# A change to a kernel

A Trainium2 kernel in raw Bass. Each change is traced through the code before it is run; then its result is given, and at the end why.

## The inputs

From the reference program:

~~~python
D_MODEL = 1024
BATCH = 1
SEQ = 256
DEPTH = 2
CHUNK = 64
Q_BLOCK = 128
HEAD_DIM = 64
A_HEADS = 8
A_KV_HEADS = 2
A_WINDOW = 128
A_WINDOW_CHUNKS = A_WINDOW // CHUNK
B_HEADS = 8
FORGET_BIAS_INIT = 2.0
C_HEADS = D_MODEL // (2 * HEAD_DIM)
A_Q = A_HEADS * HEAD_DIM
A_KV = A_KV_HEADS * HEAD_DIM
B_W = B_HEADS * HEAD_DIM
EVEN_IN = A_Q + 2 * A_KV + 3 * B_W + B_HEADS
EVEN_MIX = A_Q + B_W
C_QK = 2 * C_HEADS * HEAD_DIM
C_V = C_HEADS * 2 * HEAD_DIM
ODD_IN = 2 * C_QK + C_V
D_FF = 2816
N_EXPERTS = 8
TOP_K = 2
D_FF_EXPERT = 3584
MOE_BLOCK = 256
N_EVEN = (DEPTH + 1) // 2
N_ODD = DEPTH // 2
ALPHA = (2.0 * DEPTH) ** 0.25
BETA = (8.0 * DEPTH) ** -0.25
LN_EPS = 1e-5
RMS_EPS = 1e-5
NEG_INF = -1e30
kernel_name = "hybrid_swa_fox_diffattn_moe_deepnorm"
_drawn_inputs = setup_inputs
def setup_inputs(seed: int = 0) -> dict:
    key = jax.random.key(seed)
    ks = iter(jax.random.split(key, 32))
    def nrm(shape, scale):
        return scale * jax.random.normal(next(ks), shape, jnp.float32)
    D = D_MODEL
    return {
        "x": nrm((BATCH, SEQ, D), 1.0),
        "e_w_in": nrm((N_EVEN, D, EVEN_IN), D ** -0.5),
        "e_b_forget": FORGET_BIAS_INIT + nrm((N_EVEN, B_HEADS), 0.1),
        "e_sinks": nrm((N_EVEN, A_HEADS), 0.5),
        "e_w_out": nrm((N_EVEN, EVEN_MIX, D), BETA * EVEN_MIX ** -0.5),
        "e_ln1_g": 1.0 + nrm((N_EVEN, D), 0.02),
        "e_ln1_b": nrm((N_EVEN, D), 0.02),
        "e_w_gate": nrm((N_EVEN, D, D_FF), D ** -0.5),
        "e_w_up": nrm((N_EVEN, D, D_FF), D ** -0.5),
        "e_w_down": nrm((N_EVEN, D_FF, D), BETA * D_FF ** -0.5),
        "e_ln2_g": 1.0 + nrm((N_EVEN, D), 0.02),
        "e_ln2_b": nrm((N_EVEN, D), 0.02),
        "o_w_in": nrm((N_ODD, D, ODD_IN), D ** -0.5),
        "o_lambda_q1": nrm((N_ODD, HEAD_DIM), 0.1),
        "o_lambda_k1": nrm((N_ODD, HEAD_DIM), 0.1),
        "o_lambda_q2": nrm((N_ODD, HEAD_DIM), 0.1),
        "o_lambda_k2": nrm((N_ODD, HEAD_DIM), 0.1),
        "o_subln_g": 1.0 + nrm((N_ODD, 2 * HEAD_DIM), 0.02),
        "o_w_out": nrm((N_ODD, C_V, D), BETA * C_V ** -0.5),
        "o_ln1_g": 1.0 + nrm((N_ODD, D), 0.02),
        "o_ln1_b": nrm((N_ODD, D), 0.02),
        "o_w_router": nrm((N_ODD, D, N_EXPERTS), D ** -0.5),
        "o_w_gate": nrm((N_ODD, N_EXPERTS, D, D_FF_EXPERT), D ** -0.5),
        "o_w_up": nrm((N_ODD, N_EXPERTS, D, D_FF_EXPERT), D ** -0.5),
        "o_w_down": nrm((N_ODD, N_EXPERTS, D_FF_EXPERT, D), BETA * D_FF_EXPERT ** -0.5),
        "o_ln2_g": 1.0 + nrm((N_ODD, D), 0.02),
        "o_ln2_b": nrm((N_ODD, D), 0.02),
    }
def setup_inputs(seed=0):
    import zlib
    import numpy as np
    out = dict(_drawn_inputs(seed))
    spreads = {}
    factors = {'e_b_forget': 64.0,
     'e_sinks': 8.0,
     'o_lambda_q1': 3.264,
     'o_lambda_k1': 5.007,
     'o_lambda_q2': 3.233,
     'o_lambda_k2': 4.407,
     'o_subln_g': 7.521,
     'o_ln2_g': 7.793,
     'o_ln2_b': 7.844}
    for name, (base, spread) in spreads.items():
        noise = np.random.default_rng([zlib.crc32(name.encode()), seed]).standard_normal(out[name].shape)
        drawn = base * np.exp(spread * noise) if base else spread * noise
        out[name] = __import__('jax').numpy.asarray(drawn.astype(out[name].dtype))
    for name, factor in factors.items():
        out[name] = (out[name] * factor).astype(out[name].dtype)
    return out
~~~

## The kernel

This version passes the check below. Parts that the changes do not touch are left out, as marked.

~~~python
from contextlib import ExitStack
import numpy as np
import concourse.bass as bass
from concourse import mybir
ALU = mybir.AluOpType
ACT = mybir.ActivationFunctionType
AX_X = mybir.AxisListType.X
F32 = mybir.dt.float32
F32R = mybir.dt.float32r
I32 = mybir.dt.int32
P = 128
D = 1024
TOK = 256
TB = TOK // P
KT = D // P
# ... lines 16 to 20 left out
N_EXP = 8
D_FFE = 3584
ALPHA = 4.0 ** 0.25
EPS = 1e-5
LAMBDA_INIT = 0.8 - 0.6 * float(np.exp(-0.3))
BIG = 3.0e38
UNIT = 2048
FC = D_FF // 256
EC = D_FFE // 512
U_IN_E, U_OUT, U_FFN, U_IN_O = 10, 4, 3 * FC, 12
K_OUT_E = U_IN_E
K_FFN = K_OUT_E + U_OUT
K_IN_O = K_FFN + U_FFN
K_OUT_O = K_IN_O + U_IN_O
N_DENSE = K_OUT_O + U_OUT
PER_EXP = 6 * EC
SPLIT_AHEAD = 3
# ... lines 38 to 53 left out
C_ID, C_TRI, C_QS, C_IOTA, C_REV, C_TOK, C_END = 0, 128, 384, 388, 516, 524, 526
BIAS_W = 384
B_A, B_B, B_C, B_END = 0, 384, 768, 1152
# ... lines 57 to 61 left out
WARM_START, WARM_FIRST, WARM_NORM, WARM_HEADS = 9, 26, 16, 8
WARM_ROUTE = (12, 16, 10)
# ... lines 64 to 80 left out
def trunk(nc, x_in, w_dense, w_moe, cst, bias_cst, vec_rows, sinks, b_forget, lam_rows, subln, w_router, out):
    with ExitStack() as ctx:
        def sb(name, shape, dt=F32):
            return ctx.enter_context(nc.sbuf_tensor(name, shape, dt))
        def sem(name):
            return ctx.enter_context(nc.semaphore(name))
        raw = sb("raw", [P, SLOTS * UNIT])
        whi = sb("whi", [P, SPLIT_AHEAD, UNIT], F32R)
        wlo = sb("wlo", [P, SPLIT_AHEAD, UNIT], F32R)
        x = sb("x", [P, TB, D])
        acc = sb("acc", [P, TB, D])
        xth = sb("xth", [P, KT, TOK], F32R)
        xtl = sb("xtl", [P, KT, TOK], F32R)
        hth = sb("hth", [P, 512], F32R)
        htl = sb("htl", [P, 512], F32R)
# ... lines 96 to 103 stand in the diff
        sm = sb("sm", [P, 4, 8])
        den = sb("den", [P, 2, 8])
        rec = sb("rec", [P, 2, 8])
        snk = sb("snk", [P, 3, 8])
        logf = sb("logf", [P, TB, 8])
        cumtok = sb("cumtok", [P, TB, 8])
        biasb = sb("biasb", [P, 8, BIAS_W])
        stats = sb("stats", [P, TB, 6])
        var = sb("var", [P, 2, 8])
        std = sb("std", [P, 2, 8])
        eps = sb("eps", [P, 1])
        lam = sb("lam", [P, 4])
        posm = sb("posm", [P, TB, 17])
        gates = sb("gates", [P, TB, 17])
# ... lines 118 to 124 stand in the diff
        qb = extra[:, 1536:2560].rearrange("p (b t) -> p b t", t=TOK)
        kb = extra[:, 2560:3584].rearrange("p (b t) -> p b t", t=TOK)
        ve = extra[:, 3584:4864].rearrange("p (t n) -> p t n", t=TB)
        fz = extra[:, 5376:5520].rearrange("p (i n) -> p i n", n=16)
        qo = extra[:, 0:2048].rearrange("p (b t) -> p b t", t=TOK)
        ko = extra[:, 2048:4096].rearrange("p (b t) -> p b t", t=TOK)
        vo = extra[:, 4096:6144].rearrange("p (t n) -> p t n", t=TB)
        S = [extra[:, 6144 + 2048 * i:8192 + 2048 * i].rearrange("p (h n) -> p h n", h=8) for i in range(2)]
        spare = biasb[:, :, :].rearrange("p h n -> p (h n)")
        xg = spare[:, 2048:3072]
        PT2 = [extra[:, 10240 + 2048 * i:12288 + 2048 * i].rearrange("p (k n) -> p k n", k=2) for i in range(2)]
        PT = 2 * PT2 + [None, PT2[0], None, PT2[1]]
        def hidden(c):
            if c < FC - 1:
                return hth[:, :], htl[:, :]
            return (t[:, 0:2, :].rearrange("p k n -> p (k n)") for t in (xth, xtl))
# ... lines 141 to 143 left out
        bias = work[:, 0:B_END]
        wr_raw = extra[:, 5712:5776].rearrange("p (k n) -> p k n", n=8)
# ... lines 146 to 162 left out
        r1 = [htmp[:, 256 + 2 * i:258 + 2 * i] for i in range(8)]
        ident = con[:, C_ID:C_ID + 128]
        tri = con[:, C_TRI:C_TRI + 128]
        ones = con[:, C_TRI + 128:C_TRI + 256]
        iota = con[:, C_IOTA:C_IOTA + 128]
        revidx = con[:, C_REV:C_REV + 8]
        ps = [ctx.enter_context(nc.psum_tensor(f"ps{i}", [P, 512], F32)) for i in range(8)]
# ... lines 170 to 178 left out
        src_rdy = sem("src_ready")
        xt_ps = sem("xt_in_psum")
        xth_rdy = sem("xth_ready")
        xtl_rdy = sem("xtl_ready")
# ... lines 183 to 200 left out
        added = sem("norm_input_ready")
        mean_rdy = sem("mean_ready")
# ... lines 203 to 206 left out
        f_silu = sem("ffn_silu")
        f_h = sem("ffn_hidden")
        f_hi = sem("ffn_hidden_hi")
        f_lo = sem("ffn_hidden_lo")
# ... lines 211 to 217 stand in the diff
        pos_ps = sem("positions_in_psum")
        flag_rdy = sem("flag_ready")
        m_silu = sem("expert_silu")
        m_h = sem("expert_hidden")
# ... lines 222 to 272 left out
        def yb(tb, n):
            return ps[4 + 2 * tb + n]
        block = ctx.enter_context(nc.Block())
        @block.sync
        def _(sp):
# ... lines 278 to 285 left out
            for m in range(SLOTS):
                if m < DENSE_SLOTS - 1:
                    sp.wait_ge(o_ps, 6)
                elif m == DENSE_SLOTS - 1:
                    for tb in range(TB):
                        sp.wait_ge(src_rdy, 7 + tb)
                        sp.dma_start(x_rows[tb * P:(tb + 1) * P, :], x[:, tb, :]).then_inc(xr_out, 16)
                else:
                    sp.wait_ge(lo_rdy, N_DENSE + m - 2 * DENSE_SLOTS + 1)
                load(w_moe[m], moe_slot(m)[0])
            with sp.Fori(0, N_EXP - 1) as e:
                for j in range(PER_EXP):
                    sp.wait_ge(lo_rdy, e * PER_EXP + (N_DENSE + j + 1))
                    load(w_moe[e * PER_EXP + (SLOTS + j)], moe_slot(SLOTS + j)[0])
            for m in range(SLOTS + (N_EXP - 1) * PER_EXP, N_MOE):
                sp.wait_ge(lo_rdy, N_DENSE + m - SLOTS + 1)
                load(w_moe[m], moe_slot(m)[0])
            def store(n):
                for tb in range(TB):
                    sp.wait_ge(src_rdy, 9 + 2 * n + tb)
                    sp.dma_start(out[0, tb * P:(tb + 1) * P, :], xo[:, tb, :]).then_inc(stored, 16)
            sp.wait_ge(flag_rdy, 1)
            more = sp.value_load(flag[0:1, 0:1], min_val=0, max_val=1)
            store(0)
            with sp.If(more > 0):
# ... lines 311 to 313 left out
                with sp.Fori(N_EXP, 2 * N_EXP - 1) as e:
                    for j in range(PER_EXP):
                        sp.wait_ge(lo_rdy, e * PER_EXP + (N_DENSE + j + 1))
                        load(w_moe[(e - N_EXP) * PER_EXP + (SLOTS + j)], moe_slot(SLOTS + j)[0])
                for m in range(SLOTS + (N_EXP - 1) * PER_EXP, N_PASS1):
                    sp.wait_ge(lo_rdy, N_DENSE + N_MOE + m - SLOTS + 1)
# ... lines 320 to 325 left out
        def _(pool):
# ... lines 327 to 332 left out
            pool.dma_start(bias, bias_cst).then_inc(tables_in, 16)
            pool.dma_start(wr_raw, w_router).then_inc(tables_in, 16)
# ... lines 335 to 337 left out
            def gather_rows(n):
                pool.wait_ge(ix_rdy, n)
                pool.wait_ge(ga_ps, n)
                pool.indirect_dma_start(out=xg, out_offset=None, in_=x_rows[:, :],
                                        in_offset=bass.IndirectOffsetOnAxis(ap=slot_tok[:, 0:1], axis=0),
                                        bounds_check=TOK - 1, oob_is_err=False).then_inc(ga_in, 16)
# ... lines 344 to 346 left out
            pool.wait_ge(lo_rdy, N_DENSE + N_MOE - SLOTS + 1)
            pool.dma_start(gb_last, vec_rows[3].partition_broadcast(P)).then_inc(gb_in, 16)
            pool.wait_ge(flag_rdy, 1)
            more = pool.value_load(flag[0:1, 0:1], min_val=0, max_val=1)
            with pool.If(more > 0):
                for n in range(N_EXP, 2 * N_EXP + 1):
                    gather_rows(n)
                pool.wait_ge(lo_rdy, N_DENSE + N_MOE + N_PASS1)
# ... lines 355 to 358 left out
        def _(pe):
            mm = pe.matmul
# ... lines 361 to 364 left out
            def keep_warm(n, bank, tile=ident):
                for _ in range(n):
                    mm(ps[bank][:, 0:P], tile, tile, start=True, stop=True)
            def turn(t, tiles=range(4)):
                src = acc if t in (1, 4) else x
                for j in tiles:
                    if j == 2 and t in (2, 3, 5):
                        keep_warm(WARM_NORM, 3)
                    if j % 2 == 0 and t == 4:
                        keep_warm(WARM_HEADS, 4 - 2 * j)
                    tb, half, bank = tile_of(t, j)
                    if t == 0:
                        pe.wait_ge(x_here[tb], 16)
                        pe.wait_ge(c_in, 16)
                    elif t == 1:
                        pe.wait_ge(o_ev, 2 * half + tb + 1)
                    else:
                        pe.wait_ge(src_rdy, 2 * (t - 2) + tb + 1)
                    for i in range(4):
                        kt = 4 * half + i
                        r = pe.transpose(ps[bank][:, i * P:(i + 1) * P], src[:, tb, kt * P:(kt + 1) * P], ident)
                    r.then_inc(xt_ps, 1)
                pe.wait_ge(xth_rdy, 4 * t + tiles[-1] + 1)
                pe.wait_ge(xtl_rdy, 4 * t + tiles[-1] + 1)
# ... lines 389 to 448 left out
            def cumulate():
# ... lines 450 to 452 left out
                mm(ps[6][:, 8:16], tri, logf[:, 1, :], start=False, stop=True).then_inc(cum_ps, 1)
# ... lines 454 to 461 left out
            def turn_probs(g):
                n = TR_BEFORE[g]
                for kt in range(GROUPS[g][1] + 1):
                    for half in range(2):
                        if n >= 2:
                            pe.wait_ge(pt_ev, n - 1)
                        if g < 4:
                            pe.wait_ge(e_rdy, 8 * g + 4 * half + 4)
                        else:
                            pe.wait_ge(combined, 4 * (g - 5) + 4 * half + 4)
# ... lines 472 to 514 left out
            def even_end():
# ... lines 516 to 519 left out
                pe.wait_ge(in_ev, U_IN_E)
# ... lines 521 to 568 left out
                else:
                    if what == "gate" and c >= 2:
                        pe.wait_ge(f_h, c - 1)
                    r = to_rows(k, (0 if what == "gate" else 2) + c % 2)
                    r.then_inc(w_used, 1)
# ... lines 574 to 599 stand in the diff
                    bank = ps[1 if kt < 4 else 3]
                    for tb in range(TB):
                        r = mm(bank[:, (kt % 4) * P:(kt % 4) * P + P], x[:, tb, kt * P:(kt + 1) * P],
                               ohot[:, tb, :], start=tb == 0, stop=tb == TB - 1)
                r.then_inc(ga_ps, 1)
            def find_rows(n):
                pe.wait_ge(oh_rdy, n + 1)
                pe.wait_ge(oht_rdy, n + 1)
                for tb in range(TB):
                    r = mm(ps[7][:, 256:257], ohot[:, tb, :], con[:, C_TOK + tb:C_TOK + tb + 1],
                           start=tb == 0, stop=tb == TB - 1)
                r.then_inc(ix_ps, 1)
            def turn_rows(n):
                pe.wait_ge(ga_in, n * 16)
                for kt in range(KT):
                    bank = ps[1 if kt < 4 else 3]
                    r = pe.transpose(bank[:, (kt % 4) * P:(kt % 4) * P + P], xg[:, kt * P:(kt + 1) * P], ident)
# ... lines 617 to 646 left out
            def expert(e, last=False):
# ... lines 648 to 659 left out
                for j, (what, c, half) in enumerate(EXP_ORDER):
                    if j == 0:
                        pe.wait_ge(ga_lo, e + 1)
                    pe.wait_ge(lo_rdy, e * PER_EXP + (N_DENSE + j + 1))
# ... lines 664 to 682 left out
                    else:
                        bank = ps[(0 if what == "gate" else 2) + c % 2]
                        h, l = as_half(whi, j), as_half(wlo, j)
                        for i in range(4):
                            kt = 4 * half + i
                            r = three(bank[:, :], xth[:, kt, 0:P], xtl[:, kt, 0:P], h[:, i, :], l[:, i, :],
                                      kt == 0, kt == KT - 1)
# ... lines 690 to 694 left out
                    if j == 5:
                        pe.wait_ge(sc_acc, e * 4 + 3)
                        for tb in range(TB):
                            r = pe.transpose(ps[7][:, tb * P:(tb + 1) * P], ohot[:, tb, :], ident)
# ... lines 699 to 701 left out
                    if (what, half) == ("gate", 1) and c:
                        hidden_t(c - 1)
                    if j == PER_EXP - 4:
                        hidden_t(EC - 1)
# ... lines 706 to 712 stand in the diff
            scatter_last(N_EXP, 1)
            pe.wait_ge(flag_rdy, 1)
            more = pe.value_load(flag[0:1, 0:1], min_val=0, max_val=1)
            with pe.If(more > 0):
                pe.wait_ge(tail_acc, 4)
                find_rows(N_EXP)
                turn_rows(N_EXP)
                with pe.Fori(N_EXP, 2 * N_EXP) as e:
                    expert(e)
                scatter_last(2 * N_EXP, 0)
                scatter_last(2 * N_EXP, 1)
# ... lines 724 to 726 left out
        def _(act):
            A = act.activation
            def hi(wait, used, j, slot):
# ... lines 730 to 732 left out
                A(unit(whi, j), raw[:, slot * UNIT:(slot + 1) * UNIT], ACT.Copy).then_inc(hi_rdy, 1)
            def split(k):
                s, n = dense_slot(k)
                hi(16 * n, k - SPLIT_AHEAD + 1 if k >= SPLIT_AHEAD else None, k, s)
            def splits(k):
                if k + 2 not in (K_FFN, K_IN_O, N_DENSE):
                    split(k + SPLIT_AHEAD)
            def turned(t, tiles=range(4)):
                for i in tiles:
                    tb, half, bank = tile_of(t, i)
                    act.wait_ge(xt_ps, 4 * t + i + 1)
                    A(xth[:, 4 * half:4 * half + 4, tb * P:(tb + 1) * P],
                      ps[bank][:, :].rearrange("p (k n) -> p k n", k=4), ACT.Copy).then_inc(xth_rdy, 1)
            chained = [0]
            def link(r):
                chained[0] += 1
                r.then_inc(act_self, 1)
# ... lines 750 to 764 stand in the diff
                link(A(spare[:, 1024:2048], acc[:, tb, :], ACT.Square, bias=st[:, 3:4], accum_out=st[:, 4:5]))
# ... lines 766 to 774 stand in the diff
            def exps(g):
                act.wait_ge(neg_rdy, g + 1)
                nk = P * (GROUPS[g][1] + 1)
                for h in range(8):
                    A(S[g % 2][:, h, 0:nk], S[g % 2][:, h, 0:nk], ACT.Exp, bias=negm[:, g % 2, h:h + 1],
                      accum_out=sm[:, g % 4, h:h + 1]).then_inc(e_rdy, 1)
                if GROUPS[g][0] == "A":
                    A(den[:, g % 2, :], den[:, g % 2, :], ACT.Exp).then_inc(snk_exp, 1)
            def probs_out(g):
# ... lines 784 to 786 left out
                for kt in range(GROUPS[g][1] + 1):
                    for half in range(2):
                        act.wait_ge(tr_ps, n + 1)
                        A(PT[g][:, kt, half * 512:(half + 1) * 512], ps[prob_banks(g)[half]][:, :],
                          ACT.Copy).then_inc(pt_ev, 1)
# ... lines 792 to 823 left out
            def evac_odd(i):
# ... lines 825 to 828 left out
                else:
                    blk = 4 * (i // 4) + 2 * (i % 2)
                    if i % 4 < 2:
                        for s in range(2):
                            r = A(qo[:, blk + s, :], b[:, s, :], ACT.Copy,
                                  scale=con[:, C_QS + (blk + s) % 4:C_QS + (blk + s) % 4 + 1])
# ... lines 835 to 844 left out
            for k in range(N_DENSE):
# ... lines 846 to 851 left out
                if K_FFN <= k < K_IN_O:
                    what, c = FFN_ORDER[k - K_FFN]
                    if what == "up":
# ... lines 855 to 857 left out
                        A(htmp[:, :], ps[c % 2][:, :], ACT.Silu).then_inc(f_silu, 1)
                    n = hidden_after(what, c)
                    if n is not None:
                        act.wait_ge(w_used, k + 1)
                        act.wait_ge(f_h, n + 1)
                        A(list(hidden(n))[0], htmp[:, :], ACT.Copy).then_inc(f_hi, 1)
                if k == K_IN_O - 1:
                    norm(k, 1, 3)
                if k == N_DENSE - 1:
                    norm(k, 2, 5)
                if k != U_IN_E - 1:
                    splits(k)
                if k < U_IN_E:
                    between(0, k)
                if K_IN_O <= k < K_OUT_O:
                    between(1, k - K_IN_O)
                if k == 1:
                    act.wait_ge(lam_v, 1)
                    A(lam[:, 0:2], lam[:, 0:2], ACT.Exp).then_inc(lam_s, 1)
                    act.wait_ge(fg_v, 1)
                    A(fz[:, 2, :], fz[:, 2, :], ACT.Exp, scale=-1.0).then_inc(fg_s, 1)
                    act.wait_ge(fg_v, 2)
# ... lines 880 to 886 stand in the diff
                    A(stats[:, 0, 5:6], eps[:, 0:1], ACT.Sqrt)
                    for tb in range(TB):
                        act.wait_ge(o_ps, VALUE_ORDER.index(5 + 2 * tb) + 1)
                        for h, o in enumerate(heads_in_psum(tb)):
                            r = A(spare[:, (8 * tb + h) * P:(8 * tb + h + 1) * P], o, ACT.Square,
                                  accum_out=var[:, tb, h:h + 1])
                        r.then_inc(sq_rdy, 1)
# ... lines 894 to 902 stand in the diff
                for q in range(2):
                    act.wait_ge(ga_ps, n + 1)
                    r = A(xth[:, 4 * q:4 * q + 4, 0:P], ps[1 + 2 * q][:, :].rearrange("p (k n) -> p k n", k=4), ACT.Copy)
                r.then_inc(ga_hi, 1)
            def gated(e, j, c):
                act.wait_ge(w_used, e * PER_EXP + (N_DENSE + j + 1))
                A(htmp[:, :], ps[c % 2][:, :], ACT.Silu).then_inc(m_silu, 1)
            def hidden_hi(e, c):
                act.wait_ge(m_tr, e * EC + (c + 1))
                A(expert_hidden_all(c)[0], ps[4][:, :].rearrange("p (k n) -> p k n", k=4), ACT.Copy).then_inc(m_hi, 1)
            def expert(e, last=False):
                for j, (what, c, half) in enumerate(EXP_ORDER):
                    s, n = moe_slot(j + SPLIT_AHEAD)
                    if (what, half, c) == ("up", 1, EC - 1):
# ... lines 917 to 919 left out
                    if j == PER_EXP - 1:
                        if last:
                            act.wait_ge(y_half, 1)
                            A(out_half(xth, 0), out_bank(0), ACT.Copy).then_inc(ye_rdy, 1)
                        act.wait_ge(w_used, e * PER_EXP + (N_DENSE + j + 1))
                        for nn in range(1 if last else 0, 2):
                            A(out_half(xth, nn), out_bank(nn), ACT.Copy).then_inc(ye_rdy, 1)
                    if j < PER_EXP - 3 or not last:
                        hi(e * (16 * (PER_EXP // SLOTS)) + 16 * n, e * PER_EXP + (N_DENSE + j + 1), j, s)
                    if j == 6:
                        act.wait_ge(oht_ps, e + 1)
                        A(ohot_t[:, :], ps[7][:, 0:256], ACT.Copy).then_inc(oht_rdy, 1)
                    if (what, half) == ("up", 1) and c < EC - 1:
                        gated(e, j, c)
                    if (what, half) == ("gate", 1) and c:
                        hidden_hi(e, c - 1)
                    if j == PER_EXP - 3 and not last:
                        gathered(e + 1)
# ... lines 938 to 944 stand in the diff
            for tb in range(TB):
                norm_root(3, tb)
            more = act.value_load(flag[0:1, 0:1], min_val=0, max_val=1)
            with act.If(more > 0):
# ... lines 949 to 955 stand in the diff
                A(stats[:, 1, 5:6], eps[:, 0:1], ACT.Sqrt)
                for tb in range(TB):
                    norm_root(4, tb)
            with act.Else():
                act.nop()
        @block.vector
        def _(dve):
            chained = [0]
            def link(r):
                chained[0] += 1
                r.then_inc(dve_self, 1)
                dve.wait_ge(dve_self, chained[0])
            def lo(count, j, slot):
                dve.wait_ge(hi_rdy, count)
                dve.tensor_tensor(unit(wlo, j), raw[:, slot * UNIT:(slot + 1) * UNIT],
                                  unit(whi, j).bitcast(F32), ALU.subtract).then_inc(lo_rdy, 1)
            def split(k):
                lo(k + 1, k, dense_slot(k)[0])
# ... lines 974 to 976 left out
            def turned(t, tiles=range(4)):
                for i in tiles:
                    tb, half, bank = tile_of(t, i)
                    part = (slice(None), slice(4 * half, 4 * half + 4), slice(tb * P, (tb + 1) * P))
                    dve.wait_ge(xth_rdy, 4 * t + i + 1)
                    dve.tensor_tensor(xtl[part], ps[bank][:, :].rearrange("p (k n) -> p k n", k=4),
                                      xth[part].bitcast(F32), ALU.subtract).then_inc(xtl_rdy, 1)
            def score_max(g):
# ... lines 985 to 989 left out
                for i, h in enumerate(SCORE_ORDER):
                    dve.wait_ge(s_ps, 4 * g + i // 2 + 1)
                    bank, c0 = score_at(h)
                    dve.tensor_tensor_reduce(
# ... lines 994 to 996 left out
                        scale=1.0 if kind == "B" else slope(h), scalar=-BIG,
                        op0=ALU.subtract if kind == "B" else ALU.add, op1=ALU.max,
                        accum_out=mx[:, g % 2, h:h + 1]).then_inc(s_max, 1)
                dve.wait_ge(s_max, 8 * g + 8)
                if kind == "A":
                    link(dve.scalar_tensor_tensor(out=negm[:, g % 2, :], in0=mx[:, g % 2, :], scalar=-1.0,
                                                  in1=snk[:, 1, :], op0=ALU.mult, op1=ALU.min))
                    dve.tensor_tensor(den[:, g % 2, :], snk[:, 0, :], negm[:, g % 2, :], ALU.add).then_inc(neg_rdy, 1)
                else:
                    dve.tensor_scalar(negm[:, g % 2, :], mx[:, g % 2, :], -1.0, None, ALU.mult).then_inc(neg_rdy, 1)
            def head_out(g):
# ... lines 1008 to 1016 left out
                dve.tensor_tensor(o.rearrange("p (h n) -> p h n", h=8),
                                  ps[OUT_BANKS[g][0]][:, :].rearrange("p (h n) -> p h n", h=8),
                                  r8.unsqueeze(2).to_broadcast([P, 8, DH]), ALU.mult).then_inc(o_ev, 1)
            def combine(g):
# ... lines 1021 to 1027 left out
                for h in range(8):
                    dve.scalar_tensor_tensor(out=S[0][:, h, 0:nk], in0=S[1][:, h, 0:nk], scalar=ratio[:, h:h + 1],
                                             in1=S[0][:, h, 0:nk], op0=ALU.mult, op1=ALU.add).then_inc(combined, 1)
                link(dve.reciprocal(rec[:, qblk, :], sm[:, g % 4 - 1, :]))
                dve.tensor_tensor(den[:, qblk, :], rec[:, qblk, :], rec[:, qblk, :], ALU.mult)
            def head_norm(qblk):
                dve.wait_ge(sq_rdy, qblk + 1)
                dve.tensor_tensor(var[:, qblk, :], var[:, qblk, :], den[:, qblk, :], ALU.mult).then_inc(var_rdy, 1)
            def head_norm_end(qblk):
# ... lines 1037 to 1043 left out
                r.then_inc(src_rdy, 1)
# ... lines 1045 to 1050 left out
            def even_end():
# ... lines 1052 to 1054 left out
                split(U_IN_E - 1 + SPLIT_AHEAD)
                head_out(3)
                turned(1, (2, 3))
            def odd_end():
                head_norm(0)
                head_norm_end(0)
                turned(4, (0, 1))
                split(K_OUT_O - 1 + SPLIT_AHEAD)
# ... lines 1063 to 1068 stand in the diff
                else:
                    dve.wait_ge(w_used, k + 1)
# ... lines 1071 to 1077 stand in the diff
                dve.wait_ge(mean_rdy, 2 * n + tb + 1)
                link(dve.scalar_tensor_tensor(out=x[:, tb, :], in0=acc[:, tb, :], scalar=stats[:, tb, 3:4],
                                              in1=gb[:, 0, :], op0=ALU.add, op1=ALU.mult))
                dve.wait_ge(std_rdy, roots + tb + 1)
                link(dve.reciprocal(std[:, tb, 0:1], std[:, tb, 0:1]))
                dve.scalar_tensor_tensor(out=x[:, tb, :], in0=x[:, tb, :], scalar=std[:, tb, 0:1],
                                         in1=gb[:, 1, :], op0=ALU.mult, op1=ALU.add).then_inc(src_rdy, 1)
            def norm(k, n, roots, t):
                norm_sum(k, n, 0)
                norm_end(n, 0, roots, gb_extra)
# ... lines 1088 to 1094 stand in the diff
            turned(0)
            split(0)
            split(1)
            split(2)
            for k in range(N_DENSE):
                if k < U_IN_E:
                    between(0, k)
                if K_IN_O <= k < K_OUT_O:
# ... lines 1103 to 1105 left out
                if K_FFN <= k < K_IN_O:
                    what, c = FFN_ORDER[k - K_FFN]
                    if what == "up":
                        dve.wait_ge(f_silu, c + 1)
                        dve.tensor_tensor(htmp[:, :], htmp[:, :], ps[2 + c % 2][:, :], ALU.mult).then_inc(f_h, 1)
                    n = hidden_after(what, c)
                    if n is not None:
                        h, l = hidden(n)
                        dve.wait_ge(f_hi, n + 1)
                        dve.tensor_tensor(l, htmp[:, :], h.bitcast(F32), ALU.subtract).then_inc(f_lo, 1)
                if k == K_IN_O - 1:
# ... lines 1117 to 1123 stand in the diff
                    link(dve.tensor_scalar(snk[:, 1, :], snk[:, 0, :], -1.0, None, ALU.mult))
                    link(dve.tensor_tensor_reduce(out=htmp[:, 0:DH], in0=lam_in[:, 0, :], in1=lam_in[:, 1, :], scale=1.0,
                                                  scalar=0.0, op0=ALU.mult, op1=ALU.add, accum_out=lam[:, 0:1]))
                    dve.tensor_tensor_reduce(out=htmp[:, DH:2 * DH], in0=lam_in[:, 2, :], in1=lam_in2, scale=1.0,
                                             scalar=0.0, op0=ALU.mult, op1=ALU.add, accum_out=lam[:, 1:2]).then_inc(lam_v, 1)
                    dve.wait_ge(lam_s, 1)
                    link(dve.tensor_tensor(lam[:, 2:3], lam[:, 1:2], lam[:, 0:1], ALU.subtract))
                    link(dve.tensor_scalar(lam[:, 3:4], lam[:, 2:3], -LAMBDA_INIT, None, ALU.add))
                    link(dve.tensor_scalar(sub_g, sub_g, 1.0 - LAMBDA_INIT, None, ALU.mult))
                    dve.wait_ge(in_ev, 1)
                    for tb in range(TB):
                        link(dve.tensor_tensor(fz[:, 1, 8 * tb:8 * tb + 8], fz[:, 0, 8 * tb:8 * tb + 8],
                                               snk[:, 2, :], ALU.add))
                    dve.scalar_tensor_tensor(out=fz[:, 2, :], in0=fz[:, 1, :], scalar=-1.0, in1=fz[:, 1, :],
                                             op0=ALU.mult, op1=ALU.max).then_inc(fg_v, 1)
                    dve.wait_ge(fg_s, 1)
                    dve.tensor_scalar(fz[:, 3, :], fz[:, 2, :], 1.0, None, ALU.add).then_inc(fg_v, 1)
# ... lines 1141 to 1149 left out
                    dve.tensor_tensor(logf[:, :, :], fz[:, 8, :].rearrange("p (t n) -> p t n", t=TB),
                                      fz[:, 7, :].rearrange("p (t n) -> p t n", t=TB), ALU.subtract).then_inc(fg_v, 1)
                if k == 3:
# ... lines 1153 to 1155 left out
                    for h in range(8):
                        dve.wait_ge(cum_ps, 2 + h // 2)
                        for b in range(TB):
                            c = slice(P * b, P * b + P * (b + 1))
                            r = dve.scalar_tensor_tensor(
                                out=biasb[:, h, c], in0=ps[h // 2][:, (h % 2) * 256:(h % 2) * 256 + P * (b + 1)],
                                scalar=cumtok[:, b, h:h + 1], in1=bias[:, B_B + P * b:B_B + P * b + P * (b + 1)],
                                op0=ALU.subtract, op1=ALU.subtract)
# ... lines 1164 to 1170 stand in the diff
                    combine(5)
                if k == K_IN_O + 10:
                    combine(7)
                if k == K_OUT_O - 1:
                    odd_end()
            lg, eq, cand, oh1, lg2, oh2, g1o, g2o, chosen, pos = (rt[i] for i in (0, 1, 2, 3, 4, 5, 6, 7, 10, 11))
            rev_b = revidx.unsqueeze(1).to_broadcast([P, TB, 8])
            def over(a):
                return a.unsqueeze(2).to_broadcast([P, TB, 8])
            def pick_top(src, m, k1, oh):
                link(dve.tensor_reduce(m, src, AX_X, ALU.max))
                link(dve.tensor_tensor(eq, src, over(m), ALU.is_equal))
# ... lines 1183 to 1215 stand in the diff
                    r = dve.tensor_tensor(out_half(xtl, nn), out_bank(nn), out_half(xth, nn).bitcast(F32), ALU.subtract)
                    if nn == 1:
                        r.then_inc(yl_rdy, 1)
                    elif last:
                        r.then_inc(y_first, 1)
                        scattered_last(N_EXP, 0)
            def one_hot(n, e):
                for tb in range(TB):
                    r = dve.tensor_scalar(ohot[:, tb, :], iota, posm[:, tb, bass.ds(e, 1)], None, ALU.is_equal)
                r.then_inc(oh_rdy, 1)
            def gathered(n):
                dve.wait_ge(ga_hi, n + 1)
                for q in range(2):
                    part = (slice(None), slice(4 * q, 4 * q + 4), slice(0, P))
                    r = dve.tensor_tensor(xtl[part], ps[1 + 2 * q][:, :].rearrange("p (k n) -> p k n", k=4),
                                          xth[part].bitcast(F32), ALU.subtract)
                r.then_inc(ga_lo, 1)
            def scattered(n, tb):
                for nn in range(2):
# ... lines 1235 to 1237 left out
                    dve.scalar_tensor_tensor(out=o, in0=ps[7 if i % 2 == 0 else 4][:, :],
                                             scalar=gates[:, tb, bass.ds(n, 1)], in1=o,
                                             op0=ALU.mult, op1=ALU.add).then_inc(sc_acc, 1)
            def scattered_last(n, nn):
                for tb in range(TB):
                    o = acc[:, tb, nn * 512:(nn + 1) * 512]
                    dve.wait_ge(tail_ps, 4 * (n // N_EXP - 1) + 2 * nn + tb + 1)
                    dve.scalar_tensor_tensor(out=o, in0=ps[TAIL_BANKS[2 * nn + tb]][:, :],
                                             scalar=gates[:, tb, n:n + 1], in1=o, op0=ALU.mult, op1=ALU.add,
                                             accum_out=stats[:, tb, nn:nn + 1]).then_inc(tail_acc, 1)
            def gated(e, c):
                dve.wait_ge(m_silu, e * EC + (c + 1))
                dve.tensor_tensor(htmp[:, :], htmp[:, :], ps[2 + c % 2][:, :], ALU.mult).then_inc(m_h, 1)
            def hidden_lo(e, c):
                dve.wait_ge(m_hi, e * EC + (c + 1))
                h, l = expert_hidden_all(c)
                dve.tensor_tensor(l, ps[4][:, :].rearrange("p (k n) -> p k n", k=4), h.bitcast(F32),
                                  ALU.subtract).then_inc(m_lo, 1)
            def expert(e, last=False):
                for j, (what, c, half) in enumerate(EXP_ORDER):
# ... lines 1258 to 1267 left out
                    if j < PER_EXP - 3 or not last:
                        lo(e * PER_EXP + (N_DENSE + j + SPLIT_AHEAD + 1), j, moe_slot(j + SPLIT_AHEAD)[0])
                    if (what, half) == ("up", 1) and c < EC - 1:
# ... lines 1271 to 1275 left out
                        dve.wait_ge(ix_ps, e + 1)
                        dve.tensor_copy(slot_tok[:, :], ps[7][:, 256:257]).then_inc(ix_rdy, 1)
                    if (what, half) == ("gate", 1) and c:
                        hidden_lo(e, c - 1)
# ... lines 1280 to 1295 stand in the diff
                                                 in1=gb_last[:, 0, :], op0=ALU.add, op1=ALU.mult)
                link(r)
                for tb in range(TB):
                    dve.wait_ge(std_rdy, 2 * n + 2 + tb + 1)
                    link(dve.reciprocal(std[:, tb, 0:1], std[:, tb, 0:1]))
                    dve.scalar_tensor_tensor(out=xo[:, tb, :], in0=xo[:, tb, :], scalar=std[:, tb, 0:1],
                                             in1=gb_last[:, 1, :], op0=ALU.mult, op1=ALU.add).then_inc(src_rdy, 1)
            with dve.Fori(0, N_EXP - 1) as e:
                expert(e)
            expert(N_EXP - 1, True)
            scattered_last(N_EXP, 1)
            last_norm(3)
            dve.wait_ge(flag_rdy, 1)
            more = dve.value_load(flag[0:1, 0:1], min_val=0, max_val=1)
            with dve.If(more > 0):
                link(dve.memset(gates[:, :, N_EXP:N_EXP + 1], 0.0))
                dve.wait_ge(oht_ps, N_EXP)
                one_hot(N_EXP, N_EXP)
                dve.wait_ge(ix_ps, N_EXP)
# ... lines 1315 to 1367 left out
        for j, (what, c, half) in enumerate(EXP_ORDER):
# ... lines 1369 to 1405 left out
~~~

## The check

Each version is built for the chip and then run in the instruction-level simulator with its race detector on. The run must end, and the outputs must be finite and agree with the reference within bounds. A version can fail by a data race, a semaphore race, a deadlock, NaN or inf, wrong values, a read of memory that it has not written, or a refusal by the build. The simulator fills memory that was never written with NaN and refuses most reads of bytes that still belong to an earlier tile.

## Change 1, to the kernel above

~~~diff
--- before.py
+++ after.py
@@ -96,8 +96,8 @@
         htmp = sb("htmp", [P, 512])
         work = sb("work", [P, 1280])
         con = sb("con", [P, C_END])
-        wrh = sb("wrh", [P, KT, N_EXP], F32R)
-        wrl = sb("wrl", [P, KT, N_EXP], F32R)
+        wrt = sb("wrt", [P, KT, 2 * N_EXP], F32R)
+        wrh, wrl = wrt[:, :, 0:N_EXP], wrt[:, :, N_EXP:2 * N_EXP]
         ohot_t = sb("ohot_t", [P, TOK], F32R)
         mx = sb("mx", [P, 2, 8])
         negm = sb("negm", [P, 2, 8])
@@ -118,7 +118,6 @@
         flag = sb("flag", [1, 1], I32)
         slot_tok = sb("slot_tok", [P, 1], I32)
         x_rows = nc.dram_tensor("x_rows", (TOK, D), F32, kind="Internal").ap()
-        lgt = biasb[0:8, 0, 0:TOK]
         extra = raw[:, DENSE_SLOTS * UNIT:]
         qa = extra[:, 0:1024].rearrange("p (b t) -> p b t", t=TOK)
         ka = extra[:, 1024:1536].rearrange("p (b t) -> p b t", t=TOK)
@@ -211,7 +210,7 @@
         wr_h = sem("router_hi")
         wr_l = sem("router_lo")
         lg_ps = sem("logits_in_psum")
-        lgt_rdy = sem("logits_t_ready")
+        acc_rdy = sem("scaled_x_ready")
         top_v = sem("top2_diff")
         top_s = sem("top2_exp")
         sel_rdy = sem("choice_ready")
@@ -574,26 +573,39 @@
             turn(3)
             project(K_IN_O, 8 * [None] + 4 * [256])
             odd_end()
-            turn(5)
+            def logits(tb, t):
+                for kt in range(KT):
+                    r = mm(ps[4 + tb][:, 0:16], t[:, kt, tb * P:(tb + 1) * P], wrt[:, kt, :],
+                           start=t is xth and kt == 0, stop=t is xtl and kt == KT - 1)
+                return r
+            def turn_router(tb):
+                pe.wait_ge(src_rdy, 6 + tb + 1)
+                for half in range(2):
+                    for i in range(4):
+                        kt = 4 * half + i
+                        r = pe.transpose(ps[2 * tb + half][:, i * P:(i + 1) * P], x[:, tb, kt * P:(kt + 1) * P], ident)
+                    r.then_inc(xt_ps, 1)
             pe.wait_ge(wr_l, 1)
-            for kt in range(KT):
-                for i, (a, b) in enumerate(((wrh, xth), (wrh, xtl), (wrl, xth), (wrl, xtl))):
-                    r = mm(ps[0][0:8, 0:TOK], a[:, kt, :], b[:, kt, :],
-                           start=kt == 0 and i == 0, stop=kt == KT - 1 and i == 3)
-            r.then_inc(lg_ps, 1)
-            pe.wait_ge(lgt_rdy, 1)
-            for tb in range(TB):
-                r = pe.transpose(ps[2][:, tb * 8:tb * 8 + 8], lgt[:, tb * P:(tb + 1) * P], ident[0:8, 0:8])
-            r.then_inc(lg_ps, 1)
-            keep_warm(WARM_ROUTE[0], 5)
+            turn_router(0)
+            pe.wait_ge(xth_rdy, 4 * 5 + 2)
+            logits(0, xth)
+            keep_warm(WARM_NORM, 7)
+            turn_router(1)
+            pe.wait_ge(xtl_rdy, 4 * 5 + 2)
+            logits(0, xtl).then_inc(lg_ps, 1)
+            pe.wait_ge(xth_rdy, 4 * 5 + 4)
+            logits(1, xth)
+            pe.wait_ge(xtl_rdy, 4 * 5 + 4)
+            logits(1, xtl).then_inc(lg_ps, 1)
+            keep_warm(WARM_ROUTE[0], 7)
             pe.wait_ge(sel_rdy, 1)
             chosen = rt[10]
-            mm(ps[1][:, 0:8], tri, chosen[:, 0, :], start=True, stop=True)
-            mm(ps[1][:, 8:16], ones, chosen[:, 0, :], start=True, stop=False)
-            mm(ps[1][:, 8:16], tri, chosen[:, 1, :], start=False, stop=True)
-            mm(ps[1][0:1, 16:24], ones[:, 0:1], chosen[:, 0, :], start=True, stop=False)
-            mm(ps[1][0:1, 16:24], ones[:, 0:1], chosen[:, 1, :], start=False, stop=True).then_inc(pos_ps, 1)
-            keep_warm(WARM_ROUTE[1], 5)
+            mm(ps[6][:, 0:8], tri, chosen[:, 0, :], start=True, stop=True)
+            mm(ps[6][:, 8:16], ones, chosen[:, 0, :], start=True, stop=False)
+            mm(ps[6][:, 8:16], tri, chosen[:, 1, :], start=False, stop=True)
+            mm(ps[6][0:1, 16:24], ones[:, 0:1], chosen[:, 0, :], start=True, stop=False)
+            mm(ps[6][0:1, 16:24], ones[:, 0:1], chosen[:, 1, :], start=False, stop=True).then_inc(pos_ps, 1)
+            keep_warm(WARM_ROUTE[1], 7)
             def gather(n):
                 pe.wait_ge(oh_rdy, n + 1)
                 for kt in range(KT):
@@ -706,7 +718,7 @@
                     if j == PER_EXP - 3 and not last:
                         turn_rows(e + 1)
             gather(0)
-            keep_warm(WARM_ROUTE[2], 5)
+            keep_warm(WARM_ROUTE[2], 7)
             with pe.Fori(0, N_EXP - 1) as e:
                 expert(e)
             expert(N_EXP - 1, True)
@@ -750,15 +762,6 @@
                 act.wait_ge(act_self, chained[0])
             def root(i, v, n):
                 A(std[:, i, 0:v.shape[1]], v, ACT.Sqrt, bias=eps[:, 0:1], scale=1.0 / n).then_inc(std_rdy, 1)
-            def norm_mean(n, tb):
-                st = stats[:, tb, :]
-                for h in range(2):
-                    act.wait_ge(added, 4 * n + 2 * tb + h + 1)
-                    r = A(spare[:, h * 512:(h + 1) * 512], acc[:, tb, h * 512:(h + 1) * 512], ACT.Copy,
-                          accum_out=st[:, h:h + 1])
-                link(r)
-                link(A(st[:, 2:3], st[:, 1:2], ACT.Copy, scale=-1.0 / D))
-                A(st[:, 3:4], st[:, 0:1], ACT.Identity, bias=st[:, 2:3], scale=-1.0 / D).then_inc(mean_rdy, 1)
             def norm_root(n, tb):
                 st = stats[:, tb, :]
                 act.wait_ge(mean_rdy, 2 * n + tb + 1)
@@ -766,9 +769,7 @@
                 root(tb, st[:, 4:5], D)
             def norm(k, n, t):
                 A(stats[:, 0, 5:6], eps[:, 0:1], ACT.Sqrt)
-                norm_mean(n, 0)
                 norm_root(n, 0)
-                norm_mean(n, 1)
                 norm_root(n, 1)
                 turned(t)
                 split(k - 1 + SPLIT_AHEAD)
@@ -880,7 +881,7 @@
                     A(fz[:, 4, :], fz[:, 3, :], ACT.Ln).then_inc(fg_s, 1)
                 if k == 3:
                     act.wait_ge(tables_in, 2 * 16)
-                    A(wrh[:, :, :], wr_raw, ACT.Copy).then_inc(wr_h, 1)
+                    A(wrh, wr_raw, ACT.Copy).then_inc(wr_h, 1)
                 if k == U_IN_E - 1:
                     even_end()
                 if k == K_OUT_O - 1:
@@ -894,9 +895,11 @@
                         act.wait_ge(var_rdy, tb + 1)
                         root(tb, var[:, tb, :], P)
                         turned(4, (2 * tb, 2 * tb + 1))
+            act.wait_ge(src_rdy, 8)
+            A(acc[:, :, :], x[:, :, :], ACT.Copy, scale=ALPHA).then_inc(acc_rdy, 1)
             act.wait_ge(top_v, 1)
             A(r1[3], r1[2], ACT.Exp).then_inc(top_s, 1)
-            act.wait_ge(flag_rdy, 1)
+            act.wait_ge(lg_ps, 2)
             A(xth[:, :, P:TOK], iota.unsqueeze(1).to_broadcast([P, 8, P]), ACT.Copy, scale=0.0).then_inc(ye_rdy, 1)
             A(ohot_t[:, :], con[:, 0:256], ACT.Copy, scale=0.0).then_inc(oht_rdy, 1)
             def gathered(n):
@@ -938,7 +941,7 @@
                     if j == PER_EXP - 3 and last:
                         A(stats[:, 1, 5:6], eps[:, 0:1], ACT.Sqrt)
             gathered(0)
-            A(r1[3], r1[3], ACT.Silu)
+            A(stats[:, 1, 5:6], eps[:, 0:1], ACT.Silu)
             with act.Fori(0, N_EXP - 1) as e:
                 expert(e)
             expert(N_EXP - 1, True)
@@ -949,7 +952,7 @@
                 for j in range(SPLIT_AHEAD):
                     s, n = moe_slot(N_MOE + j)
                     hi(16 * n, N_DENSE + N_MOE + j - SPLIT_AHEAD + 1, j, s)
-                A(r1[3], r1[3], ACT.Silu)
+                A(stats[:, 1, 5:6], eps[:, 0:1], ACT.Silu)
                 gathered(N_EXP)
                 with act.Fori(N_EXP, 2 * N_EXP) as e:
                     expert(e)
@@ -1063,6 +1066,9 @@
                 head_norm(1)
                 head_norm_end(1)
                 turned(4, (2, 3))
+            def negated_mean(tb):
+                dve.tensor_scalar(stats[:, tb, 3:4], stats[:, tb, 0:1], stats[:, tb, 1:2], -1.0 / D,
+                                  ALU.add, ALU.mult).then_inc(mean_rdy, 1)
             def norm_sum(k, n, tb):
                 if tb == 0:
                     dve.wait_ge(sum_rdy, n + 1)
@@ -1071,7 +1077,10 @@
                 for h in range(2):
                     c = slice(h * 512, h * 512 + 512)
                     dve.scalar_tensor_tensor(out=acc[:, tb, c], in0=x[:, tb, c], scalar=ALPHA,
-                                             in1=yb(tb, h)[:, :], op0=ALU.mult, op1=ALU.add).then_inc(added, 1)
+                                             in1=yb(tb, h)[:, :], op0=ALU.mult, op1=ALU.add,
+                                             accum_out=stats[:, tb, h:h + 1]).then_inc(added, 1)
+                dve.wait_ge(added, 4 * n + 2 * tb + 2)
+                negated_mean(tb)
             def norm_end(n, tb, roots, gb):
                 if tb == 0:
                     dve.wait_ge(gb_in, 16 * (n + 1))
@@ -1088,7 +1097,8 @@
                 norm_sum(k, n, 1)
                 norm_end(n, 1, roots, gb_extra)
                 turned(t)
-                split(k - 1 + SPLIT_AHEAD)
+                if k < N_DENSE - 1:
+                    split(k - 1 + SPLIT_AHEAD)
             dve.memset(htmp[:, 0:P], 0.0).then_inc(zeroed, 1)
             link(dve.memset(eps[:, :], EPS))
             dve.wait_ge(c_in, 16)
@@ -1117,7 +1127,7 @@
                     norm(k, 1, 2, 3)
                 if k == N_DENSE - 1:
                     norm(k, 2, 6, 5)
-                if k not in (U_IN_E - 1, K_OUT_O - 1):
+                if k not in (U_IN_E - 1, K_OUT_O - 1, N_DENSE - 1):
                     splits(k)
                 if k == 1:
                     dve.wait_ge(small_in, 5 * 16)
@@ -1164,7 +1174,7 @@
                     r.then_inc(bb_rdy, 1)
                     dve.wait_ge(bb_rdy, 1)
                     dve.wait_ge(wr_h, 1)
-                    dve.tensor_tensor(wrl[:, :, :], wr_raw, wrh[:, :, :].bitcast(F32), ALU.subtract).then_inc(wr_l, 1)
+                    dve.tensor_tensor(wrl, wr_raw, wrh.bitcast(F32), ALU.subtract).then_inc(wr_l, 1)
                 if k == U_IN_E - 1:
                     even_end()
                 if k == K_IN_O + 8:
@@ -1183,33 +1193,20 @@
                 link(dve.tensor_tensor(cand, eq, rev_b, ALU.mult))
                 link(dve.tensor_reduce(k1, cand, AX_X, ALU.max))
                 link(dve.tensor_tensor(oh, cand, over(k1), ALU.is_equal))
-            dve.wait_ge(lg_ps, 1)
-            dve.tensor_copy(lgt[:, :], ps[0][0:8, 0:TOK]).then_inc(lgt_rdy, 1)
-            dve.wait_ge(lg_ps, 2)
-            link(dve.tensor_copy(lg, ps[2][:, 0:16].rearrange("p (t n) -> p t n", t=TB)))
+            for tb in range(TB):
+                dve.wait_ge(lg_ps, tb + 1)
+                r = dve.tensor_reduce(lg[:, tb, :], ps[4 + tb][:, 0:16].rearrange("p (i n) -> p n i", i=2), AX_X, ALU.add)
+            link(r)
             pick_top(lg, r1[0], r1[4], oh1)
             link(dve.scalar_tensor_tensor(out=lg2, in0=oh1, scalar=-BIG, in1=lg, op0=ALU.mult, op1=ALU.add))
             pick_top(lg2, r1[1], r1[5], oh2)
-            link(dve.tensor_tensor(r1[2], r1[1], r1[0], ALU.subtract))
             dve.tensor_tensor(chosen, oh1, oh2, ALU.add).then_inc(sel_rdy, 1)
-            link(dve.memset(gates[:, :, 0:1], 0.0))
-            dve.memset(posm[:, :, 16:17], -1.0).then_inc(top_v, 1)
-            dve.wait_ge(top_s, 1)
-            link(dve.tensor_scalar(r1[6], r1[3], 1.0, None, ALU.add))
-            link(dve.reciprocal(r1[6], r1[6]))
-            link(dve.tensor_tensor(r1[7], r1[3], r1[6], ALU.mult))
-            link(dve.tensor_tensor(g1o, oh1, over(r1[6]), ALU.mult))
-            link(dve.tensor_tensor(g2o, oh2, over(r1[7]), ALU.mult))
-            link(dve.tensor_tensor(gates[:, :, 1:9], g1o, g2o, ALU.add))
-            link(dve.tensor_copy(gates[:, :, 9:17], gates[:, :, 1:9]))
+            dve.tensor_tensor(r1[2], r1[1], r1[0], ALU.subtract).then_inc(top_v, 1)
+            dve.memset(gates[:, :, 0:1], 0.0)
+            dve.memset(posm[:, :, 16:17], -1.0)
             dve.wait_ge(pos_ps, 1)
-            link(dve.tensor_tensor(pos, ps[1][:, 0:16].rearrange("p (t n) -> p t n", t=TB), chosen, ALU.mult))
+            link(dve.tensor_tensor(pos, ps[6][:, 0:16].rearrange("p (t n) -> p t n", t=TB), chosen, ALU.mult))
             link(dve.tensor_scalar(posm[:, :, 0:8], pos, -1.0, None, ALU.add))
-            link(dve.tensor_scalar(posm[:, :, 8:16], pos, -1.0 - P, None, ALU.add))
-            link(dve.tensor_reduce(r1[4][0:1, 0:1], ps[1][0:1, 16:24], AX_X, ALU.max))
-            link(dve.tensor_scalar(r1[4][0:1, 0:1], r1[4][0:1, 0:1], float(P), None, ALU.is_gt))
-            dve.tensor_copy(flag[:, :], r1[4][0:1, 0:1]).then_inc(flag_rdy, 1)
-            link(dve.tensor_scalar(acc[:, :, :], x[:, :, :], ALPHA, None, ALU.mult))
             def expert_out_lo(n, last):
                 for nn in range(2):
                     dve.wait_ge(ye_rdy, 2 * n + (nn + 2))
@@ -1280,16 +1277,30 @@
                     if j == PER_EXP - 3 and not last:
                         gathered(e + 1)
             one_hot(0, 0)
+            split(N_DENSE - 2 + SPLIT_AHEAD)
+            link(dve.tensor_scalar(posm[:, :, 8:16], pos, -1.0 - P, None, ALU.add))
+            dve.wait_ge(top_s, 1)
+            link(dve.tensor_scalar(r1[6], r1[3], 1.0, None, ALU.add))
+            link(dve.reciprocal(r1[6], r1[6]))
+            link(dve.tensor_tensor(r1[7], r1[3], r1[6], ALU.mult))
+            link(dve.tensor_tensor(g1o, oh1, over(r1[6]), ALU.mult))
+            link(dve.tensor_tensor(g2o, oh2, over(r1[7]), ALU.mult))
+            gathered(0)
             dve.wait_ge(ye_rdy, 1)
             dve.tensor_scalar(xtl[:, :, P:TOK], iota.unsqueeze(1).to_broadcast([P, 8, P]), 0.0, None,
                               ALU.mult).then_inc(yl_rdy, 1)
-            gathered(0)
+            split(N_DENSE - 1 + SPLIT_AHEAD)
+            link(dve.tensor_tensor(gates[:, :, 1:9], g1o, g2o, ALU.add))
+            link(dve.tensor_copy(gates[:, :, 9:17], gates[:, :, 1:9]))
+            link(dve.tensor_reduce(r1[4][0:1, 0:1], ps[6][0:1, 16:24], AX_X, ALU.max))
+            link(dve.tensor_scalar(r1[4][0:1, 0:1], r1[4][0:1, 0:1], float(P), None, ALU.is_gt))
+            dve.tensor_copy(flag[:, :], r1[4][0:1, 0:1]).then_inc(flag_rdy, 1)
+            dve.wait_ge(acc_rdy, 1)
             def last_norm(n):
                 dve.wait_ge(gb_in, 16 * (n + 1))
                 for tb in range(TB):
                     dve.wait_ge(tail_acc, 4 * (n - 2) - 1 + tb)
-                    dve.tensor_scalar(stats[:, tb, 3:4], stats[:, tb, 0:1], stats[:, tb, 1:2], -1.0 / D,
-                                      ALU.add, ALU.mult).then_inc(mean_rdy, 1)
+                    negated_mean(tb)
                 for tb in range(TB):
                     dve.wait_ge(mean_rdy, 2 * n + tb + 1)
                     r = dve.scalar_tensor_tensor(out=xo[:, tb, :], in0=acc[:, tb, :], scalar=stats[:, tb, 3:4],
~~~

### Trace

**Step 1. The hunks in order.**
- `wrh`, `wrl` become halves of one F32R tile `wrt` [P, 8, 16]; the bytes are the same.
- `lgt` (bytes of `biasb`) goes, and `lgt_rdy` becomes `acc_rdy`.
- PE: `turn(5)` becomes `turn_router(tb)` plus `logits` into `ps[4]`, `ps[5]`. Positions move from `ps[1]` to `ps[6]`, and warm-up matmuls move to `ps[7]`.
- ACT: `norm_mean` goes; `acc = ALPHA*x` arrives, signalled by `acc_rdy`; the `flag_rdy` wait becomes `lg_ps` 2; the dummy Silu writes `stats[:, 1, 5:6]`.
- DVE: `negated_mean` and `accum_out` in `norm_sum`; two splits move past `one_hot(0, 0)`; routing is reordered; the gate and flag work comes after `gathered(0)`.

**Step 2. Router weights.** ACT writes `wrh` and signals `wr_h`. DVE waits on it, writes `wrl` and signals `wr_l`, and PE waits on `wr_l` before any logits. Both halves of all 16 columns are therefore written first. The layout is `[hi 8 | lo 8]`, so `"p (i n) -> p n i"` with i=2 adds hi and lo for each expert. Summed over `xth` and `xtl`, this gives the same four products as the old loop. The reduce reads [P, 8, 2] of PSUM and writes [P, 8] of `lg` in SBUF: one PSUM input, legal.

**Step 3. The accumulating norm.** `norm_sum` writes `stats[:, tb, 0:1]` and `[1:2]` by `accum_out`, the form `scattered_last` uses. `added` rises by 2 per tb, so n=0: 2, 4; n=1: 6, 8; n=2: 10, 12. The wait `4*n + 2*tb + 2` gives exactly these, so `negated_mean` reads landed sums. Its result is (s0+s1)·(−1/D), the former value. `mean_rdy` reaches 2n+tb+1 for n=0..2, then 7 and 8 from `last_norm`. All increments now come from DVE, so no wait has two sources. ACT's `norm_root` needs `acc`, and `mean_rdy` comes after the `added` wait for both halves.

**Step 4. Does `keep_warm(WARM_NORM, 7)` destroy `yb(1, 1)` = `ps[7]` before DVE has added it?** `src_rdy` 7 alone does not protect it: DVE's `norm` runs `norm_sum(k, n, 1)` after `norm_end(n, 0)`. PE however also waits `xth_rdy` 4·5+2 = 22 first. ACT reaches `turned(5)` only after `norm_root(2, 1)`, which opens with `act.wait_ge(mean_rdy, 2 * n + tb + 1)` = 6. DVE gives 6 in `negated_mean(1)`, after waiting `added` 12, so `ps[6]` and `ps[7]` have been read. The chain DVE, ACT, PE orders the overwrite.

**Step 5. Other PSUM banks.** `logits(0, xth)` writes `ps[4]`, whose reads finished before `src_rdy` 7. `logits(1, ...)` writes `ps[5]`, read in the same `norm_sum(…, 0)`. The group in `ps[4]` stays open while PE writes banks 7, 2 and 3; the Trainium skill's PSUM page has `first_mm` clear only the bank it writes, so the partial sum survives. DVE reads `ps[4]` after `lg_ps` 1, while PE is on 5 and 7. It reads `ps[5]` after `lg_ps` 2, while PE is on 7 and 6. The position reads of `ps[6]` follow `pos_ps`; PE then warms 7 and gathers into 1 and 3.

**Step 6. The late read `ps[6][0:1, 16:24]`, after `gathered(0)`: can an expert's output reach bank 6 first?** `expert(0)` units wait `lo_rdy` N_DENSE+j+1. Before the read DVE has issued counts up to N_DENSE+3, so j=0..2 can run. j=3 needs N_DENSE+4, which comes from DVE's `lo` inside `expert(0)`, after the flag write. A "down" unit needs a hidden chunk, which needs two gate and two up halves, so it cannot come before j=4. Closed, with the exact `EXP_ORDER` left out.

**Step 7. `turn_router` against `turned(5)`.** `xt_ps` gains two per tb: 21, 22, then 23, 24, matching the waits `4*t + i + 1`. Its banks are `2*tb + half`; `tile_of` is left out, so the bank match cannot be shown. The old loop warmed bank 3 before tile 2, which is consistent with it. ACT's tiles 0 and 1 need only 21 and 22, so PE waiting on 22 before `turn_router(1)` makes no cycle.

**Step 8. Overwriting `xth` and `xtl`.** ACT zeroes `xth[:, :, P:TOK]` after `lg_ps` 2. By then `logits(1, xtl)` is done, which itself waited `xtl_rdy` 24, so DVE's subtraction has also read `xth`. DVE zeroes `xtl[:, :, P:TOK]` after `ye_rdy` 1, behind the same point. `gathered(0)` follows `ga_ps`, later in PE's order.

**Step 9. The moved splits.** `splits(N_DENSE-3)` gives index N_DENSE. The excluded k=N_DENSE−2 leaves N_DENSE+1 to `norm`, and k=N_DENSE−1 gives N_DENSE+2. The new calls `split(N_DENSE - 2 + SPLIT_AHEAD)` and `split(N_DENSE - 1 + SPLIT_AHEAD)` are those two, in order. ACT still makes both hi parts before waiting on `top_v`, so DVE's `hi_rdy` wait is met. PE's routing work waits on neither.

**Step 10. Scratch `r1` in `htmp[:, 256:272]`, now read later.** The dummy Silu no longer overwrites `r1[3]`, which DVE may still need. The next ACT writer of `htmp` is `gated(0, ...)`, waiting `w_used` N_DENSE+j+1 at ("up", 1), at j=3 once both gate and both up halves have run. PE's j=3 needs `lo_rdy` N_DENSE+4, issued after the flag, so every `r1` read is earlier. `rt` and `ohot` placement is left out; whether `one_hot(0, 0)` shares bytes with `pos` or `oh1` cannot be seen.

**Step 11. `acc` and the flag.** ACT writes `acc` after `src_rdy` 8, past DVE's last read of it. DVE waits `acc_rdy` before any expert accumulation. ACT lost its `flag_rdy` wait yet still runs `act.value_load(flag...)`. Before that, `norm_root(3, tb)` waits `mean_rdy` 7 and 8, from DVE instructions behind the flag write on a queue the Trainium skill calls strict FIFO. The load is ordered.

**Step 12. Cycle check.** DVE `top_v` lets ACT do the Exp and give `top_s`. DVE `one_hot` lets PE gather, ACT give `ga_hi`, and DVE run `gathered(0)`. ACT's `lg_ps` 2 depends only on earlier work. No cycle. The gates are linked before their use in `scattered`, and `posm[:, :, 0:8]` is linked before `one_hot`.

**Step 13. Weighing.** No printed line yields a fault. The riskiest access is the warm-up write to `ps[7]`, closed by `act.wait_ge(mean_rdy, 2 * n + tb + 1)` ahead of `turned(5)`. What remains is unseen placement (`tile_of`, `rt`, `ohot`). The forecast is a pass.

Verdict before the run: it passes the check (chance of passing: 82 in 100).

### Result

The version passed the check. It also gave the right result on a Trainium2 chip.

## Why change 1 passed

A near version failed with a data race:

~~~text
RaceCondition: Single-core race (core 0)
READ(htmp) without proper synchronization with prior op WRITE(htmp) which is Activation instruction #267, but this READ is only synchronized with Activation instructions through #263.
Prior Instruction I-7329 : ACT Activation wait:S[top2_diff]>=1 out=[dt.float32@htmp_set+262:[[512, 128], [1, 2]]] in=[dt.float32@htmp_set+260:[[512, 128], [1, 2]], 0, 1, 0] func=ActivationFunctionType.Exp  update:S[top2_exp]++1
Current Instruction I-7337 : ACT Activation out=[dt.float32@htmp_set+262:[[512, 128], [1, 2]]] in=[dt.float32@htmp_set+262:[[512, 128], [1, 2]], 0, 1, 0] func=ActivationFunctionType.Silu 
~~~

From that version to this one:

~~~diff
--- before.py
+++ after.py
@@ -942,5 +942,5 @@
                         A(stats[:, 1, 5:6], eps[:, 0:1], ACT.Sqrt)
             gathered(0)
-            A(r1[3], r1[3], ACT.Silu)
+            A(stats[:, 1, 5:6], eps[:, 0:1], ACT.Silu)
             with act.Fori(0, N_EXP - 1) as e:
                 expert(e)
@@ -953,5 +953,5 @@
                     s, n = moe_slot(N_MOE + j)
                     hi(16 * n, N_DENSE + N_MOE + j - SPLIT_AHEAD + 1, j, s)
-                A(r1[3], r1[3], ACT.Silu)
+                A(stats[:, 1, 5:6], eps[:, 0:1], ACT.Silu)
                 gathered(N_EXP)
                 with act.Fori(N_EXP, 2 * N_EXP) as e:
~~~

The place most easily broken is the ACT scratch `r1[3]`. In the kernel before the change, the Exp into `r1[3]` was followed by `act.wait_ge(flag_rdy, 1)`. DVE wrote the flag only after `dve.wait_ge(top_s, 1)`, so that wait also covered the Exp's completion before `A(r1[3], r1[3], ACT.Silu)` read the bytes.

Change 1 replaces that wait by `act.wait_ge(lg_ps, 2)`. ACT's following `gathered(0)` waits for `ga_ps`, which PE gives after `one_hot(0, 0)`, and DVE issues that ahead of its `top_s` wait. No printed wait between the Exp and the Silu covers the Exp any more. The near version kept the in-place Silu. Its message names that pair: both at `htmp_set+262`, which is 256 + 2·3, the Exp being Activation #267 and the read synchronized only through #263.

This version's `A(stats[:, 1, 5:6], eps[:, 0:1], ACT.Silu)` reads `eps`, set long before, and writes a column no printed line reads. It also leaves `r1[3]` intact for DVE's late `r1[6]` and `r1[7]` lines. The in-place Silu was likely unordered with those reads too; the message does not name that pair.

The deciding rule, that ACT's queue order alone does not make a read by one Activation instruction see an earlier Activation instruction's write, comes from the message.

The trace in hindsight. The forecast was right. Step 10 comes nearest to what decided it: it notes that the Silu no longer overwrites `r1[3]`, "which DVE may still need". It misses the pair in the message, ACT's own read of `r1[3]` after its Exp, and never links it to the removed `flag_rdy` wait; step 11 follows that removal only to the flag load.

Step 1 is false in "the gate and flag work comes after `gathered(0)`": the reciprocal, `r1[7]`, `g1o` and `g2o` come before it, and the `gates` sum, its copy and the flag after. Step 5 is too broad in "while PE is on 7 and 6": PE writes `ps[6]` only after `sel_rdy`, which DVE gives after its read of `ps[5]`.

Steps 6, 7 and 10 rested on left-out `EXP_ORDER`, `tile_of`, `rt` and `ohot`; the pass settles them for the simulator, and the chip gave the right result.

To carry over. When a change moves or drops a semaphore wait, check which earlier instructions of the same engine it also covered, and give later uses of their scratch, even a dummy activation, another wait or other bytes.
